# Stream order and weight plan in the second half of a hybrid HGRN2 and sliding-window attention layer

A Trainium2 kernel in Tile, reviewed for correctness before it was run.

## The reference

~~~python
import math
import numpy as np
import jax
import jax.numpy as jnp
from jax import lax
D_MODEL = 1024
BATCH = 1
SEQ = 512
DEPTH = 2
EXPAND = 2
MIX_WIDTH = EXPAND * D_MODEL
HG_WIDTH = MIX_WIDTH // 2
HG_HEAD_DIM = 128
HG_HEADS = HG_WIDTH // HG_HEAD_DIM
HG_CHUNK = 64
ATT_WIDTH = MIX_WIDTH - HG_WIDTH
ATT_HEAD_DIM = 64
ATT_HEADS = ATT_WIDTH // ATT_HEAD_DIM
ATT_KV_HEADS = max(1, ATT_HEADS // 8)
ATT_GROUP = ATT_HEADS // ATT_KV_HEADS
KV_WIDTH = ATT_KV_HEADS * ATT_HEAD_DIM
WINDOW = 128
ATT_BLOCK = 128
ATT_SCALE = 1.0 / math.sqrt(ATT_HEAD_DIM)
ROPE_THETA = 10000.0
NORM_EPS = 1e-6
NEG_INF = -1e30
LB_FLOOR = 1e-20
SPLIT_SIZES = (HG_WIDTH, HG_WIDTH, HG_WIDTH, HG_WIDTH, ATT_WIDTH, KV_WIDTH, KV_WIDTH, ATT_WIDTH)
IN_WIDTH = int(sum(SPLIT_SIZES))
SPLIT_POINTS = tuple(int(v) for v in np.cumsum(SPLIT_SIZES)[:-1])
kernel_name = "hymba_hgrn2_swa_sink_hybrid"
def rms_norm(x, g):
    xf = x.astype(jnp.float32)
    y = xf * lax.rsqrt(jnp.mean(xf * xf, axis=-1, keepdims=True) + NORM_EPS)
    return (y * g.astype(jnp.float32)).astype(x.dtype)
def rotary(x, pos):
    half = x.shape[-1] // 2
    inv_freq = ROPE_THETA ** (-jnp.arange(half, dtype=jnp.float32) / half)
    ang = pos.astype(jnp.float32)[:, None] * inv_freq[None, :]
    cos = jnp.cos(ang)[None, :, None, :]
    sin = jnp.sin(ang)[None, :, None, :]
    xf = x.astype(jnp.float32)
    x1, x2 = xf[..., :half], xf[..., half:]
    return jnp.concatenate([x1 * cos - x2 * sin, x2 * cos + x1 * sin], axis=-1).astype(x.dtype)
def hgrn2(q, f_logit, i, lb):
    B, S, _ = q.shape
    C, H, D = HG_CHUNK, HG_HEADS, HG_HEAD_DIM
    nC = S // C
    lb = lb.astype(jnp.float32)
    qf = jax.nn.silu(q.astype(jnp.float32))
    logf = jnp.logaddexp(jnp.log(jnp.maximum(lb, LB_FLOOR)),
                         jnp.log1p(-lb) + jax.nn.log_sigmoid(f_logit.astype(jnp.float32)))
    k = -jnp.expm1(logf)
    def chunks(t):
        return t.reshape(B, nC, C, H, D).transpose(1, 0, 3, 2, 4)
    qc, kc, vc, gc = chunks(qf), chunks(k), chunks(i.astype(jnp.float32)), chunks(logf)
    bc = jnp.cumsum(gc, axis=3)
    causal = jnp.tril(jnp.ones((C, C), dtype=bool))[None, None, :, :, None]
    def step(state, xs):
        qch, kch, vch, b = xs
        b_last = b[:, :, C - 1:C, :]
        diff = b[:, :, :, None, :] - b[:, :, None, :, :]
        decay = jnp.where(causal, jnp.exp(jnp.where(causal, diff, 0.0)), 0.0)
        scores = jnp.einsum('bhtd,bhsd,bhtsd->bhts', qch, kch, decay)
        o = jnp.einsum('bhts,bhsv->bhtv', scores, vch)
        o = o + jnp.einsum('bhtd,bhdv->bhtv', qch * jnp.exp(b), state)
        state = jnp.exp(b_last[:, :, 0, :])[..., None] * state + \
            jnp.einsum('bhsd,bhsv->bhdv', kch * jnp.exp(b_last - b), vch)
        return state, o
    s0 = jnp.zeros((B, H, D, D), dtype=jnp.float32)
    _, o = lax.scan(step, s0, (qc, kc, vc, bc))
    return o.transpose(1, 0, 3, 2, 4).reshape(B, S, H, D)
def sliding_window_attention(q, k, v, sinks):
    B, S = q.shape[0], q.shape[1]
    L, KV, G, D = ATT_BLOCK, ATT_KV_HEADS, ATT_GROUP, ATT_HEAD_DIM
    nB = S // L
    qb = q.reshape(B, nB, L, KV, G, D)
    kb = k.reshape(B, nB, L, KV, D)
    vb = v.reshape(B, nB, L, KV, D)
    k_prev = jnp.concatenate([jnp.zeros_like(kb[:, :1]), kb[:, :-1]], axis=1)
    v_prev = jnp.concatenate([jnp.zeros_like(vb[:, :1]), vb[:, :-1]], axis=1)
    kw = jnp.concatenate([k_prev, kb], axis=2)
    vw = jnp.concatenate([v_prev, vb], axis=2)
    s = jnp.einsum('bnqkgd,bnskd->bnkgqs', qb, kw).astype(jnp.float32) * ATT_SCALE
    qpos = jnp.arange(L)[:, None] + L
    kpos = jnp.arange(2 * L)[None, :]
    diff = qpos - kpos
    band = (diff >= 0) & (diff < WINDOW)
    key_exists = (jnp.arange(nB)[:, None] * L - L + jnp.arange(2 * L)[None, :]) >= 0
    mask = band[None, :, :] & key_exists[:, None, :]
    s = jnp.where(mask[None, :, None, None, :, :], s, NEG_INF)
    sink = jnp.broadcast_to(sinks.astype(jnp.float32).reshape(KV, G)[None, None, :, :, None, None],
                            s.shape[:-1] + (1,))
    p = jax.nn.softmax(jnp.concatenate([s, sink], axis=-1), axis=-1)[..., :-1]
    o = jnp.einsum('bnkgqs,bnskd->bnqkgd', p.astype(v.dtype), vw)
    return o.reshape(B, S, KV * G * D)
def hybrid_layer(x, w_in, w_out, g_pre, g_post, lb, g_head, sinks):
    B, S, _ = x.shape
    h = rms_norm(x, g_pre)
    proj = jnp.einsum('bsd,de->bse', h, w_in)
    q_h, f_h, i_h, z_h, q_a, k_a, v_a, z_a = jnp.split(proj, SPLIT_POINTS, axis=-1)
    o_h = hgrn2(q_h, f_h, i_h, lb)
    o_h = rms_norm(o_h, g_head).reshape(B, S, HG_WIDTH).astype(z_h.dtype) * jax.nn.silu(z_h)
    pos = jnp.arange(S)
    q_a = rotary(q_a.reshape(B, S, ATT_HEADS, ATT_HEAD_DIM), pos)
    k_a = rotary(k_a.reshape(B, S, ATT_KV_HEADS, ATT_HEAD_DIM), pos)
    v_a = v_a.reshape(B, S, ATT_KV_HEADS, ATT_HEAD_DIM)
    o_a = sliding_window_attention(q_a, k_a, v_a, sinks).astype(z_a.dtype) * jax.nn.silu(z_a)
    y = jnp.einsum('bse,ed->bsd', jnp.concatenate([o_h, o_a], axis=-1), w_out)
    return x + rms_norm(y, g_post)
def setup_inputs(seed: int = 0) -> dict:
    key = jax.random.key(seed)
    ks = jax.random.split(key, 9)
    x = jax.random.normal(ks[0], (BATCH, SEQ, D_MODEL), dtype=jnp.float32)
    w_in = jax.random.normal(ks[1], (DEPTH, D_MODEL, IN_WIDTH), dtype=jnp.float32) * D_MODEL ** -0.5
    w_out = jax.random.normal(ks[2], (DEPTH, MIX_WIDTH, D_MODEL), dtype=jnp.float32) * MIX_WIDTH ** -0.5
    g_pre = 1.0 + 0.05 * jax.random.normal(ks[3], (DEPTH, D_MODEL), dtype=jnp.float32)
    g_post = 1.0 + 0.05 * jax.random.normal(ks[4], (DEPTH, D_MODEL), dtype=jnp.float32)
    lb_param = 0.1 * jax.random.normal(ks[5], (DEPTH, HG_WIDTH), dtype=jnp.float32)
    g_head = 1.0 + 0.05 * jax.random.normal(ks[6], (DEPTH, HG_HEAD_DIM), dtype=jnp.float32)
    sinks = jax.random.normal(ks[7], (DEPTH, ATT_HEADS), dtype=jnp.float32)
    return {"x": x, "w_in": w_in, "w_out": w_out, "g_pre": g_pre, "g_post": g_post,
            "lb_param": lb_param, "g_head": g_head, "sinks": sinks}
def reference(x, w_in, w_out, g_pre, g_post, lb_param, g_head, sinks):
    p = jax.nn.softmax(lb_param.astype(jnp.float32), axis=0)
    lower_bounds = jnp.cumsum(p, axis=0) - p[0:1]
    for l in range(DEPTH):
        x = hybrid_layer(x, w_in[l], w_out[l], g_pre[l], g_post[l], lower_bounds[l], g_head[l], sinks[l])
    return x
_drawn_inputs = setup_inputs
def setup_inputs(seed=0):
    import zlib
    import numpy as np
    out = dict(_drawn_inputs(seed))
    spreads = {}
    factors = {'lb_param': 7.75, 'sinks': 4.523}
    for name, (base, spread) in spreads.items():
        noise = np.random.default_rng([zlib.crc32(name.encode()), seed]).standard_normal(out[name].shape)
        drawn = base * np.exp(spread * noise) if base else spread * noise
        out[name] = jnp.asarray(drawn.astype(out[name].dtype))
    for name, factor in factors.items():
        out[name] = (out[name] * factor).astype(out[name].dtype)
    return out
~~~

## The kernel before

This version deadlocked:

~~~text
DeadlockException: Deadlock detected!
Tile q_3969 (needed by I-3970, InstActivation from kernel.py::379) is waiting for a slot of tag 'q' (without tag= or offset=, a tile's tag is its name) of pool 'big' (bufs=6); all of that tag's slots are held by q_2155, q_2194, q_2641, q_2725, q_3424, q_3504.
Tile pj_4117 (needed by I-4118, InstMatmult from kernel.py::161) is waiting for a slot of tag 'pj' (without tag= or offset=, a tile's tag is its name) of pool 'ps' (bufs=2); all of that tag's slots are held by pj_3944, pj_4028.
Tile whi_4167 (needed by I-4169, InstTensorCopy from kernel.py::151) is waiting for a slot of tag 'whi' (without tag= or offset=, a tile's tag is its name) of pool 'wp' (bufs=9); all of that tag's slots are held by whi_3865, whi_3871, whi_3908, whi_3914, whi_3973, whi_3979, whi_4057, whi_4063, whi_4161.
Tile raw_4185 (needed by I-4186, InstDMACopy from kernel.py::139) is waiting for a slot of tag 'raw' (without tag= or offset=, a tile's tag is its name) of pool 'wp' (bufs=3); all of that tag's slots are held by raw_4061, raw_4159, raw_4165.
If the tiles on a line above must be live at the same time, raise bufs= for their tag or give some of them another tag.
  line 638, in kernel: with tile.TileContext(nc) as tc:
~~~

~~~python
from contextlib import ExitStack
import numpy as np
import concourse.bass as bass
import concourse.tile as tile
from concourse import mybir
from concourse._compat import with_exitstack
F32 = mybir.dt.float32
F32R = mybir.dt.float32r
U8 = mybir.dt.uint8
AF = mybir.ActivationFunctionType
ALU = mybir.AluOpType
AX = mybir.AxisListType
D_MODEL = 1024
SEQ = 512
DEPTH = 2
NT = SEQ // 128
KT = D_MODEL // 128
HEADS = 8
ATT_HEADS = 16
SCALE = 1.0 / np.sqrt(64.0)
EPS = 1e-6
NEG = -1e30
FLOOR = 1e-20
NSLAB = 12
QA, IV, FQ, ZA, ZH = 0, 2, 4, 8, 10
W_BUFS = 9
RAW_BUFS = 3
def merge(*streams):
    live = [[g, 0.0, float(total)] for g, total in streams]
    while live:
        s = min(live, key=lambda e: e[1] / e[2])
        try:
            s[1] += next(s[0]) or 1.0
        except StopIteration:
            live.remove(s)
def chain(*gens):
    for g in gens:
        yield from g
def drain(g):
    for _ in g:
        pass
@with_exitstack
def hybrid_kernel(ctx: ExitStack, tc: tile.TileContext, x, wkv, win, wout, g_pre, g_post, lbp, ghead, sinks,
                  ident_c, cos_f, sin_f, cos_t, sin_t, amask_c, bmask_c, m4_c, m8_c, m16_c, out):
    nc = tc.nc
    P = 128
    const = ctx.enter_context(tc.tile_pool(name="const", bufs=1))
    wp = ctx.enter_context(tc.tile_pool(name="wp", bufs=W_BUFS))
    hp = ctx.enter_context(tc.tile_pool(name="hp", bufs=1))
    big = ctx.enter_context(tc.tile_pool(name="big", bufs=1))
    tp = ctx.enter_context(tc.tile_pool(name="tp", bufs=2))
    sm = ctx.enter_context(tc.tile_pool(name="sm", bufs=4))
    ps = ctx.enter_context(tc.tile_pool(name="ps", bufs=2, space=bass.MemoryType.PSUM))
    dr = ctx.enter_context(tc.tile_pool(name="dr", bufs=1, space=bass.MemoryType.DRAM))
    def pj():
        return ps.tile([P, 512], F32, tag="pj", name="pj", bufs=2)
    def sc():
        return ps.tile([P, 512], F32, tag="sc", name="sc", bufs=4)
    def ac():
        return ps.tile([P, 512], F32, tag="ac", name="ac", bufs=2)
    def tmp(i, dt=F32, shape=(P, 512), bufs=None):
        return tp.tile(list(shape), dt, tag=f"t{i}", name=f"t{i}", bufs=bufs or 2)
    def const_tile(src, shape, dt, name):
        t = const.tile(shape, dt, name=name)
        nc.sync.dma_start(t, src)
        return t
    ident = const_tile(ident_c, [P, P], F32, "ident")
    amask = const_tile(amask_c, [P, P], U8, "amask")
    bmask = const_tile(bmask_c, [P, P], U8, "bmask")
    lmask = {4: const_tile(m4_c, [P, 64], U8, "m4"), 8: const_tile(m8_c, [P, 64], U8, "m8"),
             16: const_tile(m16_c, [P, 64], U8, "m16")}
    kcos = const_tile(cos_t, [P, NT, 32], F32, "kcos")
    ksin = const_tile(sin_t, [P, NT, 32], F32, "ksin")
    neg = const.tile([P, 1], F32, name="neg")
    nc.vector.memset(neg, NEG)
    mhalf = const.tile([P, 4], F32, name="mhalf")
    nc.vector.memset(mhalf, -0.5)
    gh = const_tile(ghead.rearrange("l d -> d l"), [P, DEPTH], F32, "gh")
    snk = const.tile([P, DEPTH, ATT_HEADS], F32, name="snk")
    nc.sync.dma_start(snk, sinks.rearrange("l h -> (l h)").partition_broadcast(P))
    nsnk = const.tile([P, DEPTH, ATT_HEADS], F32, name="nsnk")
    nc.vector.tensor_scalar(nsnk, snk, -1.0, None, op0=ALU.mult)
    a_tiles = [const.tile([P, 512], F32, name=f"a_st{i}") for i in range(2)]
    for t in a_tiles:
        nc.gpsimd.memset(t, 0.0)
    lp = const_tile(lbp.rearrange("p l h -> p (l h)"), [P, DEPTH * HEADS], F32, "lp")
    lpv = lp.rearrange("p (l h) -> p l h", l=DEPTH)
    mx = const.tile([P, HEADS], F32, name="lb_mx")
    nc.vector.tensor_tensor(mx, lpv[:, 0], lpv[:, 1], op=ALU.max)
    le = const.tile([P, DEPTH, HEADS], F32, name="lb_e")
    for l in range(DEPTH):
        nc.vector.tensor_tensor(le[:, l], lpv[:, l], mx, op=ALU.subtract)
    nc.scalar.activation(le, le, AF.Exp)
    den0 = const.tile([P, HEADS], F32, name="lb_den")
    nc.vector.tensor_tensor(den0, le[:, 0], le[:, 1], op=ALU.add)
    nc.vector.reciprocal(den0, den0)
    for l in range(DEPTH):
        nc.vector.tensor_tensor(le[:, l], le[:, l], den0, op=ALU.mult)
    lb = const.tile([P, DEPTH, HEADS], F32, name="lb")
    nc.vector.tensor_tensor(lb[:, 0], le[:, 0], le[:, 0], op=ALU.subtract)
    nc.vector.tensor_tensor(lb[:, 1], le[:, 0], le[:, 1], op=ALU.add)
    nc.vector.tensor_tensor(lb[:, 1], lb[:, 1], le[:, 0], op=ALU.subtract)
    lb_a = const.tile([P, DEPTH, HEADS], F32, name="lb_a")
    nc.vector.tensor_scalar(lb_a, lb, -1.0, 1.0, op0=ALU.mult, op1=ALU.add)
    lb_b = const.tile([P, DEPTH, HEADS], F32, name="lb_b")
    nc.vector.tensor_scalar(lb_b, lb, FLOOR, None, op0=ALU.max)
    lb_c = const.tile([P, DEPTH, HEADS], F32, name="lb_c")
    nc.vector.tensor_tensor(lb_c, lb, lb_b, op=ALU.subtract)
    x_mid = dr.tile([SEQ, D_MODEL], F32, name="x_mid")
    pieces = []
    slab_first = {}
    def plan(key, srcs):
        slab_first[key] = (len(pieces), len(srcs))
        pieces.extend(srcs)
    def plan_in(l, s):
        plan(("in", l, s), [win[l, s, k * P:(k + 1) * P, :] for k in range(KT)])
    def plan_out(l, part, ch):
        base = {"h0": 0, "h1": 4, "a0": 8, "a1": 12}[part]
        plan(("out", l, part, ch), [wout[l, ch, (base + k) * P:(base + k + 1) * P, :] for k in range(4)])
    ORDER = ["kv", QA, QA + 1, IV, FQ, IV + 1, FQ + 1, ZA, "a0", FQ + 2, ZA + 1, FQ + 3, "a1", ZH, "h0", ZH + 1, "h1"]
    for l in range(DEPTH):
        for s in ORDER:
            if s == "kv":
                plan(("kv", l), [wkv[l, k * P:(k + 1) * P, :] for k in range(KT)])
            elif isinstance(s, int):
                plan_in(l, s)
            else:
                for ch in range(2):
                    plan_out(l, s, ch)
    raws = {}
    conv = {}
    state = {"raw": 0, "conv": 0}
    def w_load(n):
        while state["raw"] < min(n, len(pieces)):
            i = state["raw"]
            src = pieces[i]
            t = wp.tile([P, 512], F32, tag="raw", name="raw", bufs=RAW_BUFS)
            v = t[:, 0:src.shape[1]]
            nc.sync.dma_start(v, src)
            raws[i] = v
            state["raw"] += 1
    def w_conv(n):
        w_load(n)
        while state["conv"] < min(n, len(pieces)):
            i = state["conv"]
            w_load(i + RAW_BUFS)
            v = raws.pop(i)
            c = v.shape[1]
            hi = wp.tile([P, 512], F32R, tag="whi", name="whi")[:, 0:c]
            lo = wp.tile([P, 512], F32R, tag="wlo", name="wlo")[:, 0:c]
            nc.scalar.copy(hi, v)
            nc.vector.tensor_tensor(lo, v, hi.bitcast(F32), op=ALU.subtract)
            conv[i] = (hi, lo)
            state["conv"] += 1
    def slab(key):
        first, n = slab_first[key]
        w_conv(first + n)
        got = [conv.pop(first + j) for j in range(n)]
        return got, first + n
    def mm3(o, sta, mov, start, stop):
        nc.tensor.matmul(o, lhsT=sta[1], rhs=mov[0], start=start, stop=False)
        nc.tensor.matmul(o, lhsT=sta[0], rhs=mov[1], start=False, stop=False)
        nc.tensor.matmul(o, lhsT=sta[0], rhs=mov[0], start=False, stop=stop)
    def proj_tok(key, ops, ncol, evac, order=range(NT)):
        w, nxt = slab(key)
        n = len(w)
        for j, tt in enumerate(order):
            o = pj()[:, 0:ncol]
            for k in range(n):
                mm3(o, ops(k, tt), w[k], k == 0, k == n - 1)
            evac(tt, o)
            w_conv(nxt + (j + 1) * 2)
            yield n * 0.65
    def proj_feat(key, hT, evac):
        w, nxt = slab(key)
        n = len(w)
        for m in range(4):
            o = pj()
            cs = slice(m * P, (m + 1) * P)
            for k in range(n):
                mm3(o, (w[k][0][:, cs], w[k][1][:, cs]), (hT[0][:, k, :], hT[1][:, k, :]), k == 0, k == n - 1)
            evac(m, o)
            w_conv(nxt + (m + 1) * 2)
            yield n * 0.65
    def split_psum(hi, lo, src):
        nc.scalar.copy(hi, src)
        nc.vector.tensor_tensor(lo, src, hi.bitcast(F32), op=ALU.subtract)
    def rstd_of(ss, n, width, tagname):
        t = sm.tile([P, n], F32, tag=tagname, name=tagname)
        nc.gpsimd.tensor_scalar(t, ss, 1.0 / width, EPS, op0=ALU.mult, op1=ALU.add)
        r = sm.tile([P, n], F32, tag=tagname + "r", name=tagname + "r")
        nc.gpsimd.tensor_tensor(r, t, mhalf[:, 0:n], op=ALU.pow)
        return r
    def halves(i, dt=F32):
        return [tmp(i, dt), tmp(i + 1, dt)]
    def load_g(g):
        t = halves(2)
        for c in range(2):
            nc.sync.dma_start(t[c], g[c * 512:(c + 1) * 512].partition_broadcast(P))
        return t
    def pre_norm(tt, xt, g, hT):
        ss = sm.tile([P, 2], F32, tag="ss", name="ss")
        for c in range(2):
            junk = tmp(6)
            nc.scalar.activation(junk, xt[c], AF.Square, accum_out=ss[:, c:c + 1])
        s1 = sm.tile([P, 1], F32, tag="s1", name="s1")
        nc.vector.tensor_tensor(s1, ss[:, 0:1], ss[:, 1:2], op=ALU.add)
        r = rstd_of(s1, 1, D_MODEL, "rn")
        for c in range(2):
            xn = tmp(4 + c)
            nc.vector.scalar_tensor_tensor(xn, xt[c], r, g[c], op0=ALU.mult, op1=ALU.mult)
            o = sc()
            for j in range(4):
                nc.tensor.transpose(o[:, j * P:(j + 1) * P], xn[:, j * P:(j + 1) * P], ident)
            ov = o.rearrange("p (k t) -> p k t", k=4)
            sl = (slice(None), slice(4 * c, 4 * c + 4), slice(tt * P, (tt + 1) * P))
            split_psum(hT[0][sl], hT[1][sl], ov)
    def new_hT():
        return (hp.tile([P, KT, SEQ], F32R, tag="hhi", name="hhi"), hp.tile([P, KT, SEQ], F32R, tag="hlo", name="hlo"))
    def layer(l, hT, last):
        hops = lambda k, tt: (hT[0][:, k, tt * P:(tt + 1) * P], hT[1][:, k, tt * P:(tt + 1) * P])
        cosf = big.tile([P, 512], F32, tag="q", name="cosf", bufs=6)
        sinf = big.tile([P, 512], F32, tag="q", name="sinf", bufs=6)
        nc.sync.dma_start(cosf, cos_f)
        nc.sync.dma_start(sinf, sin_f)
        kst = [(big.tile([P, 512], F32R, tag="fk", name="ksth", bufs=6), big.tile([P, 512], F32R, tag="fk", name="kstl", bufs=6))
               for _ in range(2)]
        vst = [big.tile([P, NT, P], F32R, tag="fk", name="vst", bufs=6) for _ in range(2)]
        def kv_evac(tt, o):
            raw = tmp(4, shape=(P, 256))
            nc.scalar.copy(raw, o)
            k4 = raw[:, 0:128].rearrange("p (v d) -> p v d", v=2)
            x1, x2 = k4[:, :, 0:32], k4[:, :, 32:64]
            cb = kcos[:, tt, :].unsqueeze(1).broadcast_to([P, 2, 32])
            sb = ksin[:, tt, :].unsqueeze(1).broadcast_to([P, 2, 32])
            kk = tmp(5, shape=(P, 2, P))
            m = sm.tile([P, 4, 2, 32], F32, tag="km", name="km", bufs=1)
            nc.gpsimd.tensor_tensor(m[:, 0], x1, cb, op=ALU.mult)
            nc.gpsimd.tensor_tensor(m[:, 1], x2, sb, op=ALU.mult)
            nc.gpsimd.tensor_tensor(m[:, 2], x2, cb, op=ALU.mult)
            nc.gpsimd.tensor_tensor(m[:, 3], x1, sb, op=ALU.mult)
            nc.gpsimd.tensor_tensor(kk[:, :, 0:32], m[:, 0], m[:, 1], op=ALU.subtract)
            nc.gpsimd.tensor_tensor(kk[:, :, 32:64], m[:, 2], m[:, 3], op=ALU.add)
            nc.scalar.copy(kk[:, :, 64:128], kk[:, :, 0:64])
            kt = sc()
            for v in range(2):
                nc.tensor.transpose(kt[:, v * P:(v + 1) * P], kk[:, v, :], ident)
            for v in range(2):
                ts_ = slice(tt * P, (tt + 1) * P)
                split_psum(kst[v][0][:, ts_], kst[v][1][:, ts_], kt[:, v * P:(v + 1) * P])
                vr = raw[:, 128 + 64 * v:192 + 64 * v]
                nc.scalar.copy(vst[v][:, tt, 0:64], vr)
                nc.vector.tensor_tensor(vst[v][:, tt, 64:128], vr, vst[v][:, tt, 0:64].bitcast(F32), op=ALU.subtract)
        qs = {}
        def qa_stream(s):
            hold = {}
            def evac(m, o):
                if m % 2 == 0:
                    hold["t0"], hold["t3"] = tmp(0), tmp(3)
                    nc.vector.tensor_tensor(hold["t0"], o, cosf, op=ALU.mult)
                    nc.vector.tensor_tensor(hold["t3"], o, sinf, op=ALU.mult)
                    return
                g = 2 * s + m // 2
                t0, t3 = hold["t0"], hold["t3"]
                t1, t2 = tmp(1), tmp(2)
                nc.vector.tensor_tensor(t1, o, sinf, op=ALU.mult)
                nc.vector.tensor_tensor(t2, o, cosf, op=ALU.mult)
                nc.gpsimd.tensor_tensor(t0, t0, t1, op=ALU.subtract)
                nc.gpsimd.tensor_tensor(t2, t2, t3, op=ALU.add)
                st = big.tile([P, 4, 512], F32R, tag="b8", name="qs", bufs=2)
                for i, r in ((0, t0), (1, t2)):
                    h, lo = tmp(4, F32R), tmp(5, F32R)
                    nc.scalar.copy(h, r)
                    nc.vector.tensor_tensor(lo, r, h.bitcast(F32), op=ALU.subtract)
                    for part, src in ((0, h), (1, lo)):
                        row = 64 * part + 32 * i
                        for hh in range(4):
                            nc.sync.dma_start(st[row:row + 32, hh, :].bitcast(F32), src[32 * hh:32 * hh + 32, :].bitcast(F32))
                qs[g] = st
            yield from proj_feat(("in", l, QA + s), hT, evac)
        oa = [big.tile([P, 512], F32, tag="oy", name="oa", bufs=12) for _ in range(8)]
        am4 = amask.unsqueeze(1).broadcast_to([P, 4, P])
        am2 = amask.unsqueeze(1).broadcast_to([P, 2, P])
        def attention(g):
            v = g // 2
            q = qs[g]
            hs = slice(4 * g, 4 * g + 4)
            for n in range(NT):
                t_ = slice(n * P, (n + 1) * P)
                mx_ = sm.tile([P, 4], F32, tag="mx", name="mx")
                cur = []
                if n == 0:
                    S = sc()
                    for h in range(4):
                        for p in range(2):
                            nc.tensor.matmul(S[:, h * P:(h + 1) * P], lhsT=q[:, h, t_], rhs=kst[v][p][:, 0:P],
                                             start=(h == 0 and p == 0), stop=(h == 3 and p == 1))
                    Sv = S.rearrange("p (h s) -> p h s", h=4)
                    nc.vector.copy_predicated(Sv, am4, neg.unsqueeze(2).broadcast_to([P, 4, P]))
                    nc.vector.tensor_reduce(mx_, Sv, axis=AX.X, op=ALU.max)
                    cur = [Sv[:, h, :] for h in range(4)]
                else:
                    for hp_ in range(2):
                        S = sc()
                        for h in range(2):
                            for p in range(2):
                                nc.tensor.matmul(S[:, h * 256:(h + 1) * 256], lhsT=q[:, 2 * hp_ + h, t_],
                                                 rhs=kst[v][p][:, (n - 1) * P:(n + 1) * P],
                                                 start=(h == 0 and p == 0), stop=(h == 1 and p == 1))
                        Sv = S.rearrange("p (h s) -> p h s", h=2)
                        nc.vector.copy_predicated(Sv[:, :, P:2 * P], am2, Sv[:, :, 0:P])
                        nc.vector.tensor_reduce(mx_[:, 2 * hp_:2 * hp_ + 2], Sv[:, :, P:2 * P], axis=AX.X, op=ALU.max)
                        cur += [Sv[:, h, P:2 * P] for h in range(2)]
                negm = sm.tile([P, 4], F32, tag="negm", name="negm")
                nc.vector.scalar_tensor_tensor(negm, mx_, -SCALE, nsnk[:, l, hs], op0=ALU.mult, op1=ALU.min)
                ds_ = sm.tile([P, 4], F32, tag="ds", name="ds")
                nc.vector.tensor_tensor(ds_, snk[:, l, hs], negm, op=ALU.add)
                pt = tmp(0)
                sums = sm.tile([P, 4], F32, tag="sums", name="sums")
                for h in range(4):
                    nc.scalar.activation(pt[:, h * P:(h + 1) * P], cur[h], AF.Exp, bias=negm[:, h:h + 1], scale=SCALE,
                                         accum_out=sums[:, h:h + 1])
                es = sm.tile([P, 4], F32, tag="es", name="es")
                nc.scalar.activation(es, ds_, AF.Exp)
                nc.vector.tensor_tensor(sums, sums, es, op=ALU.add)
                nc.vector.reciprocal(sums, sums)
                pv = pt.rearrange("p (h s) -> p h s", h=4)
                nc.vector.tensor_tensor(pv, pv, sums.unsqueeze(2).broadcast_to([P, 4, P]), op=ALU.mult)
                T = sc()
                for h in range(4):
                    nc.tensor.transpose(T[:, h * P:(h + 1) * P], pt[:, h * P:(h + 1) * P], ident)
                th, tl = tmp(1, F32R), tmp(2, F32R)
                split_psum(th, tl, T)
                U = ac()
                if n == 0:
                    terms = [(n, th), (n, tl)]
                else:
                    terms = []
                    for i, src in ((0, th), (1, tl)):
                        for which in range(2):
                            d = tmp(3 + 2 * i + which, F32R)
                            sg = -1 if which == 0 else 1
                            nc.gpsimd.affine_select(out=d.rearrange("p (h t) -> p h t", h=4),
                                                    in_=src.bitcast(F32).rearrange("p (h t) -> p h t", h=4),
                                                    pattern=[[0, 4], [-sg, P]], compare_op=ALU.is_ge, fill=0.0,
                                                    base=-which, channel_multiplier=sg)
                            terms.append((n - which, d))
                for i, (blk, d) in enumerate(terms):
                    nc.tensor.matmul(U, lhsT=vst[v][:, blk, :], rhs=d, start=(i == 0), stop=(i == len(terms) - 1))
                ul = tmp(7)
                nc.scalar.copy(ul[0:64, :], U[64:128, :])
                Uv = U.rearrange("p (a b t) -> p a b t", a=2, b=2)
                lv = ul.rearrange("p (a b t) -> p a b t", a=2, b=2)
                for b in range(2):
                    for a in range(2):
                        nc.vector.tensor_tensor(oa[2 * g + a][64 * b:64 * b + 64, t_], Uv[0:64, a, b, :], lv[0:64, a, b, :], op=ALU.add)
                yield 1.0
        vt = {}
        def iv_stream(s):
            def evac(tt, o):
                t = big.tile([P, 512], F32, tag="v", name="vt", bufs=8)
                nc.scalar.copy(t, o)
                vt[s, tt] = t
            yield from proj_tok(("in", l, IV + s), hops, 512, evac)
        fT, kT, qT = {}, {}, {}
        def fq_stream(p):
            def evac(m, o):
                h = 2 * p + m % 2
                if m < 2:
                    f = big.tile([P, 512], F32, tag="fk", name="f", bufs=6)
                    k = big.tile([P, 512], F32, tag="fk", name="k", bufs=6)
                    nc.scalar.activation(f, o, AF.Sigmoid)
                    nc.scalar.activation(k, o, AF.Sigmoid, scale=-1.0)
                    nc.vector.tensor_scalar(f, f, lb_a[:, l, h:h + 1], lb_b[:, l, h:h + 1], op0=ALU.mult, op1=ALU.add)
                    nc.gpsimd.tensor_scalar(k, k, lb_a[:, l, h:h + 1], lb_c[:, l, h:h + 1], op0=ALU.mult, op1=ALU.add)
                    fT[h], kT[h] = f, k
                else:
                    q = big.tile([P, 512], F32, tag="q", name="q", bufs=6)
                    nc.scalar.activation(q, o, AF.Silu)
                    qT[h] = q
            yield from proj_feat(("in", l, FQ + p), hT, evac)
        on = {}
        def hgrn(h):
            f, k, q = fT.pop(h), kT.pop(h), qT.pop(h)
            A = a_tiles[h % 2]
            f4 = f.rearrange("p (b j) -> p b j", j=4)
            k4 = k.rearrange("p (b j) -> p b j", j=4)
            q4 = q.rearrange("p (b j) -> p b j", j=4)
            e, re = tmp(0), tmp(1)
            e4 = e.rearrange("p (b j) -> p b j", j=4)
            re4 = re.rearrange("p (b j) -> p b j", j=4)
            nc.vector.tensor_scalar(e4[:, :, 1], f4[:, :, 2], 1e-10, None, op0=ALU.max)
            nc.vector.tensor_scalar(e4[:, :, 2], f4[:, :, 2], 1e10, 1.0, op0=ALU.mult, op1=ALU.min)
            nc.vector.tensor_tensor(e4[:, :, 0], e4[:, :, 1], f4[:, :, 1], op=ALU.mult)
            nc.vector.tensor_tensor(e4[:, :, 3], e4[:, :, 2], f4[:, :, 3], op=ALU.mult)
            nc.vector.reciprocal(re, e)
            qb, kb = tmp(2), tmp(3)
            qb4 = qb.rearrange("p (b j) -> p b j", j=4)
            kb4 = kb.rearrange("p (b j) -> p b j", j=4)
            nc.vector.tensor_tensor(qb4[:, :, 0:2], q4[:, :, 0:2], re4[:, :, 0:2], op=ALU.mult)
            nc.vector.tensor_tensor(qb4[:, :, 2:4], q4[:, :, 2:4], e4[:, :, 2:4], op=ALU.mult)
            nc.vector.tensor_tensor(kb4[:, :, 0:2], k4[:, :, 0:2], e4[:, :, 0:2], op=ALU.mult)
            nc.vector.tensor_tensor(kb4[:, :, 2:4], k4[:, :, 2:4], re4[:, :, 2:4], op=ALU.mult)
            LB = sc()
            for n in range(NT):
                c = slice(n * P, (n + 1) * P)
                nc.tensor.matmul(LB[:, c], lhsT=kb[:, c], rhs=qb[:, c], start=True, stop=True)
            nc.vector.copy_predicated(A.rearrange("p (n t) -> p n t", n=NT), bmask.unsqueeze(1).broadcast_to([P, NT, P]),
                                      LB.rearrange("p (n t) -> p n t", n=NT))
            yield 6.2
            pp = tmp(6)
            p4 = pp.rearrange("p (b j) -> p b j", j=4)
            w23 = sm.tile([P, P], F32, tag="w23", name="w23", bufs=2)
            s0 = sm.tile([P, P], F32, tag="s0", name="s0", bufs=2)
            nc.vector.tensor_tensor(p4[:, :, 1], f4[:, :, 0], f4[:, :, 1], op=ALU.mult)
            nc.vector.tensor_tensor(w23, f4[:, :, 2], f4[:, :, 3], op=ALU.mult)
            nc.vector.tensor_tensor(p4[:, :, 2], p4[:, :, 1], f4[:, :, 2], op=ALU.mult)
            nc.vector.tensor_tensor(p4[:, :, 3], p4[:, :, 1], w23, op=ALU.mult)
            qp, ks = tmp(4), tmp(5)
            qp4 = qp.rearrange("p (b j) -> p b j", j=4)
            ks4 = ks.rearrange("p (b j) -> p b j", j=4)
            nc.vector.tensor_tensor(qp4[:, :, 1:4], q4[:, :, 1:4], p4[:, :, 1:4], op=ALU.mult)
            nc.gpsimd.tensor_tensor(qp4[:, :, 0], q4[:, :, 0], f4[:, :, 0], op=ALU.mult)
            nc.gpsimd.tensor_tensor(s0, f4[:, :, 1], w23, op=ALU.mult)
            nc.scalar.copy(ks4[:, :, 3], k4[:, :, 3])
            nc.gpsimd.tensor_tensor(ks4[:, :, 2], k4[:, :, 2], f4[:, :, 3], op=ALU.mult)
            nc.gpsimd.tensor_tensor(ks4[:, :, 1], k4[:, :, 1], w23, op=ALU.mult)
            nc.gpsimd.tensor_tensor(ks4[:, :, 0], k4[:, :, 0], s0, op=ALU.mult)
            tot = p4[:, :, 3]
            yield 1.5
            lev = None
            for hh in (4, 8, 16, 32, 64):
                nb = SEQ // (2 * hh)
                qv = qp.rearrange("p (b two j) -> p b two j", two=2, j=hh)
                kv_ = ks.rearrange("p (b two j) -> p b two j", two=2, j=hh)
                if hh <= 16:
                    L = sc()
                    per = nb // NT
                    for n in range(NT):
                        nc.tensor.matmul(L[:, n * 64:(n + 1) * 64], lhsT=ks[:, n * P:(n + 1) * P],
                                         rhs=qv[:, n * per:(n + 1) * per, 1, :], start=True, stop=True)
                    Av = A.rearrange("p (n b two j) -> p n b two j", n=NT, two=2, j=hh)[:, :, :, 1, :]
                    mv = lmask[hh].rearrange("p (b j) -> p b j", j=hh).unsqueeze(1).broadcast_to([P, NT, per, hh])
                    nc.vector.copy_predicated(Av, mv, L[:, 0:256].rearrange("p (n b j) -> p n b j", n=NT, j=hh))
                elif hh == 32:
                    L = sc()
                    for n in range(NT):
                        for b in range(2):
                            o_ = n * P + 64 * b
                            nc.tensor.matmul(L[64 * b:64 * b + 32, n * 32:(n + 1) * 32], lhsT=ks[:, o_:o_ + 32],
                                             rhs=qp[:, o_ + 32:o_ + 64], start=True, stop=True)
                    Av = A.rearrange("p (n t) -> p n t", n=NT)
                    for b in range(2):
                        nc.scalar.copy(Av[64 * b:64 * b + 32, :, 64 * b + 32:64 * b + 64],
                                       L[64 * b:64 * b + 32, 0:128].rearrange("p (n t) -> p n t", n=NT))
                else:
                    L = sc()
                    for n in range(NT):
                        o_ = n * P
                        nc.tensor.matmul(L[0:64, n * 64:(n + 1) * 64], lhsT=ks[:, o_:o_ + 64],
                                         rhs=qp[:, o_ + 64:o_ + 128], start=True, stop=True)
                    nc.scalar.copy(A.rearrange("p (n t) -> p n t", n=NT)[0:64, :, 64:128],
                                   L[0:64, 0:256].rearrange("p (n t) -> p n t", n=NT))
                tv = tot.rearrange("p (b two) -> p b two", two=2)
                nc.vector.tensor_tensor(qv[:, :, 1, :], qv[:, :, 1, :], tv[:, :, 0].unsqueeze(2).broadcast_to([P, nb, hh]), op=ALU.mult)
                nc.gpsimd.tensor_tensor(kv_[:, :, 0, :], kv_[:, :, 0, :], tv[:, :, 1].unsqueeze(2).broadcast_to([P, nb, hh]), op=ALU.mult)
                t2 = sm.tile([P, nb], F32, tag=f"tot{hh}", name=f"tot{hh}", bufs=2)
                nc.vector.tensor_tensor(t2, tv[:, :, 0], tv[:, :, 1], op=ALU.mult)
                tot = t2
                yield 1.0
            KP = sc()
            for n in range(NT - 1):
                nc.tensor.transpose(KP[:, n * P:(n + 1) * P], ks[:, n * P:(n + 1) * P], ident)
            kst_ = tmp(7)
            nc.scalar.copy(kst_[:, 0:384], KP[:, 0:384])
            vs = [vt[h // 4, n][:, (h % 4) * P:(h % 4 + 1) * P] for n in range(NT)]
            SU = ac()
            for n in range(NT - 1):
                nc.tensor.matmul(SU[:, n * P:(n + 1) * P], lhsT=kst_[:, n * P:(n + 1) * P], rhs=vs[n], start=True, stop=True)
            st = sm.tile([P, 3, P], F32, tag="st", name="st", bufs=2)
            nc.scalar.copy(st[:, 0], SU[:, 0:P])
            for n in range(1, NT - 1):
                nc.vector.scalar_tensor_tensor(st[:, n], st[:, n - 1], tot[:, n:n + 1], SU[:, n * P:(n + 1) * P],
                                               op0=ALU.mult, op1=ALU.add)
            O = ac()
            for n in range(NT):
                c = slice(n * P, (n + 1) * P)
                nc.tensor.matmul(O[:, c], lhsT=A[:, c], rhs=vs[n], start=(n == 0), stop=False)
            for n in range(1, NT):
                c = slice(n * P, (n + 1) * P)
                nc.tensor.matmul(O[:, c], lhsT=qp[:, c], rhs=st[:, n - 1], start=False, stop=(n == NT - 1))
            Ov = O.rearrange("p (n t) -> p n t", n=NT)
            sq = tmp(0)
            nc.scalar.activation(sq, O, AF.Square)
            ss = sm.tile([P, 4], F32, tag="hss", name="hss")
            nc.vector.tensor_reduce(ss, sq.rearrange("p (n t) -> p n t", n=NT), axis=AX.X, op=ALU.add)
            r = rstd_of(ss, 4, P, "hr")
            nc.vector.tensor_tensor(q.rearrange("p (n t) -> p n t", n=NT), Ov, r.unsqueeze(2).broadcast_to([P, NT, P]), op=ALU.mult)
            on[h] = q
            yield 3.0
        ops_t = {}
        def za_stream(s):
            hi = big.tile([P, 4, 512], F32R, tag="b8", name="ohi", bufs=2)
            lo = big.tile([P, 4, 512], F32R, tag="b8", name="olo", bufs=2)
            def evac(m, o):
                z, g = tp.tile([P, 512], F32, tag="z0", name="z0"), tp.tile([P, 512], F32, tag="z1", name="z1", bufs=1)
                nc.scalar.activation(z, o, AF.Silu)
                nc.vector.tensor_tensor(g, z, oa[4 * s + m], op=ALU.mult)
                nc.scalar.copy(hi[:, m, :], g)
                nc.vector.tensor_tensor(lo[:, m, :], g, hi[:, m, :].bitcast(F32), op=ALU.subtract)
            ops_t["a", s] = (hi, lo)
            yield from proj_feat(("in", l, ZA + s), hT, evac)
        def zh_stream(s):
            hi = big.tile([P, 4, 512], F32R, tag="b8", name="ohi", bufs=2)
            lo = big.tile([P, 4, 512], F32R, tag="b8", name="olo", bufs=2)
            def evac(tt, o):
                z, g = tp.tile([P, 512], F32, tag="z0", name="z0"), tp.tile([P, 512], F32, tag="z1", name="z1", bufs=1)
                nc.scalar.activation(z, o, AF.Silu)
                t_ = slice(tt * P, (tt + 1) * P)
                for j in range(4):
                    nc.vector.tensor_tensor(g[:, j * P:(j + 1) * P], z[:, j * P:(j + 1) * P], on[4 * s + j][:, t_], op=ALU.mult)
                T = sc()
                for j in range(4):
                    nc.tensor.transpose(T[:, j * P:(j + 1) * P], g[:, j * P:(j + 1) * P], ident)
                Tv = T.rearrange("p (j t) -> p j t", j=4)
                nc.scalar.activation(hi[:, :, t_], Tv, AF.Copy, scale=gh[:, l:l + 1])
                nc.vector.scalar_tensor_tensor(lo[:, :, t_], Tv, gh[:, l:l + 1], hi[:, :, t_].bitcast(F32), op0=ALU.mult, op1=ALU.subtract)
            ops_t["h", s] = (hi, lo)
            yield from proj_tok(("in", l, ZH + s), hops, 512, evac)
        yt = {}
        def wo_stream(b, s, final=None):
            hi, lo = ops_t[b, s]
            ops = lambda k, tt: (hi[:, k, tt * P:(tt + 1) * P], lo[:, k, tt * P:(tt + 1) * P])
            for ch in range(2):
                def evac(tt, o):
                    if (b, s) == ("a", 0):
                        yt[tt, ch] = big.tile([P, 512], F32, tag="oy", name="y", bufs=12)
                        nc.scalar.copy(yt[tt, ch], o)
                    else:
                        nc.vector.tensor_tensor(yt[tt, ch], o, yt[tt, ch], op=ALU.add)
                    if final is not None and ch == 1:
                        final(tt)
                yield from proj_tok(("out", l, f"{b}{s}", ch), ops, 512, evac)
        hT2 = {}
        def final(tt):
            if tt == 0:
                hT2["gpost"] = load_g(g_post[l])
                if not last:
                    hT2["gpre"] = load_g(g_pre[l + 1])
                    hT2["h"] = new_hT()
            src = x if l == 0 else x_mid
            xt = halves(0)
            for c in range(2):
                nc.sync.dma_start(xt[c], src[tt * P:(tt + 1) * P, c * 512:(c + 1) * 512])
            ss = sm.tile([P, 2], F32, tag="ss", name="ss")
            for c in range(2):
                junk = tmp(6)
                nc.scalar.activation(junk, yt[tt, c], AF.Square, accum_out=ss[:, c:c + 1])
            s1 = sm.tile([P, 1], F32, tag="s1", name="s1")
            nc.vector.tensor_tensor(s1, ss[:, 0:1], ss[:, 1:2], op=ALU.add)
            r = rstd_of(s1, 1, D_MODEL, "rn")
            for c in range(2):
                y = yt[tt, c]
                nc.vector.scalar_tensor_tensor(y, y, r, hT2["gpost"][c], op0=ALU.mult, op1=ALU.mult)
                nc.vector.tensor_tensor(xt[c], xt[c], y, op=ALU.add)
                dst = out if last else x_mid
                nc.sync.dma_start(dst[tt * P:(tt + 1) * P, c * 512:(c + 1) * 512], xt[c])
            if not last:
                pre_norm(tt, xt, hT2["gpre"], hT2["h"])
        drain(proj_tok(("kv", l), hops, 256, kv_evac))
        drain(qa_stream(0))
        merge((chain(attention(0), attention(1)), 8), (qa_stream(1), 21))
        merge((chain(attention(2), attention(3)), 8), (iv_stream(0), 21))
        drain(fq_stream(0))
        hg = lambda a: (chain(hgrn(a), hgrn(a + 1)), 32)
        merge(hg(0), (chain(iv_stream(1), fq_stream(1)), 42))
        merge(hg(2), (chain(za_stream(0), wo_stream_lazy("a", 0, wo_stream, ops_t), fq_stream(2)), 62))
        merge(hg(4), (chain(za_stream(1), fq_stream(3)), 42))
        merge(hg(6), (chain(wo_stream_lazy("a", 1, wo_stream, ops_t), zh_stream(0), wo_stream_lazy("h", 0, wo_stream, ops_t)), 62))
        drain(zh_stream(1))
        drain(wo_stream("h", 1, final))
        return hT2.get("h")
    def wo_stream_lazy(b, s, f, ops_t):
        yield from f(b, s)
    w_load(RAW_BUFS)
    gpre = load_g(g_pre[0])
    hT = new_hT()
    for tt in range(NT):
        xt = halves(0)
        for c in range(2):
            nc.sync.dma_start(xt[c], x[tt * P:(tt + 1) * P, c * 512:(c + 1) * 512])
        pre_norm(tt, xt, gpre, hT)
    for l in range(DEPTH):
        hT = layer(l, hT, l == DEPTH - 1)
def _tables():
    half = 32
    inv = np.float32(10000.0) ** (-np.arange(half, dtype=np.float32) / np.float32(half))
    ang = np.arange(SEQ, dtype=np.float32)[:, None] * inv[None, :].astype(np.float32)
    c, s = np.cos(ang).astype(np.float32), np.sin(ang).astype(np.float32)
    cf = np.ascontiguousarray(np.tile(c.T, (4, 1)))
    sf = np.ascontiguousarray(np.tile(s.T, (4, 1)))
    ct = np.ascontiguousarray(c.reshape(NT, 128, half).transpose(1, 0, 2))
    st = np.ascontiguousarray(s.reshape(NT, 128, half).transpose(1, 0, 2))
    i = np.arange(128)
    am = (i[None, :] > i[:, None]).astype(np.uint8)
    bm = ((i[:, None] // 4 == i[None, :] // 4) & (i[:, None] <= i[None, :])).astype(np.uint8)
    lm = []
    for h in (4, 8, 16):
        t = i.reshape(-1, 2, h)[:, 1, :].reshape(-1)
        lm.append(((i[:, None] // (2 * h) == t[None, :] // (2 * h)) & (i[:, None] % (2 * h) < h)).astype(np.uint8))
    return [np.eye(128, dtype=np.float32), cf, sf, ct, st, am, bm] + lm
def _layout(inp):
    x = np.ascontiguousarray(inp["x"].reshape(SEQ, D_MODEL))
    w = inp["w_in"]
    q_h, f_h, i_h, z_h = (w[:, :, j * 1024:(j + 1) * 1024] for j in range(4))
    q_a, k_a, v_a, z_a = w[:, :, 4096:5120], w[:, :, 5120:5248], w[:, :, 5248:5376], w[:, :, 5376:6400]
    wkv = np.ascontiguousarray(np.concatenate([k_a, v_a], axis=2))
    qa = q_a.reshape(DEPTH, D_MODEL, 4, 4, 2, 32).transpose(0, 1, 2, 4, 3, 5).reshape(DEPTH, D_MODEL, 1024)
    fq = np.stack([f_h.reshape(DEPTH, D_MODEL, 4, 256), q_h.reshape(DEPTH, D_MODEL, 4, 256)], axis=3).reshape(DEPTH, D_MODEL, 2048)
    win = np.concatenate([qa, i_h, fq, z_a, z_h], axis=2)
    win = np.ascontiguousarray(win.reshape(DEPTH, D_MODEL, NSLAB, 512).transpose(0, 2, 1, 3))
    wout = np.ascontiguousarray(inp["w_out"].reshape(DEPTH, 2048, 2, 512).transpose(0, 2, 1, 3))
    lbp = np.ascontiguousarray(inp["lb_param"].reshape(DEPTH, HEADS, 128).transpose(2, 0, 1))
    return [x, wkv, win, wout, inp["g_pre"], inp["g_post"], lbp, inp["g_head"], inp["sinks"]]
def kernel(**inputs):
    import concourse.bacc as _bacc
    from concourse.bass_utils import run_bass_kernel_spmd as _run
    inputs = {k: np.ascontiguousarray(v) for k, v in inputs.items()}
    nc = _bacc.Bacc("TRN2", target_bir_lowering=False, num_devices=1)
    names = ["x", "wkv", "win", "wout", "g_pre", "g_post", "lbp", "g_head", "sinks",
             "ident", "cos_f", "sin_f", "cos_t", "sin_t", "amask", "bmask", "m4", "m8", "m16"]
    arrays, args = {}, []
    for name, a in zip(names, _layout(inputs) + _tables()):
        a = np.ascontiguousarray(a)
        arrays[f"in_{name}_dram"] = a
        args.append(nc.dram_tensor(f"in_{name}_dram", a.shape, mybir.dt.from_np(a.dtype), kind="ExternalInput").ap())
    args.append(nc.dram_tensor("out_0_dram", (SEQ, D_MODEL), F32, kind="ExternalOutput").ap())
    with tile.TileContext(nc) as tc:
        hybrid_kernel(tc, *args)
    r = _run(nc, [arrays], core_ids=[0])
    return r.results[0]["out_0_dram"].reshape(1, SEQ, D_MODEL)
~~~

## The change

The layer interleaves recurrent heads with projection streams so that TensorE stays busy while VectorE and ScalarE work on the heads. The change moves the second attention output projection and the first `zh_stream` ahead of `fq_stream(3)`, beside heads 4 and 5. The first four normalised heads are then consumed before the last two query tiles are produced. The weight plan `ORDER` follows the new sequence so that prefetch keeps matching use, and heads 6 and 7 run beside the `h0` output projection.

~~~diff
--- before.py
+++ after.py
@@ -116,9 +116,9 @@
         plan(("in", l, s), [win[l, s, k * P:(k + 1) * P, :] for k in range(KT)])
     def plan_out(l, part, ch):
         base = {"h0": 0, "h1": 4, "a0": 8, "a1": 12}[part]
         plan(("out", l, part, ch), [wout[l, ch, (base + k) * P:(base + k + 1) * P, :] for k in range(4)])
-    ORDER = ["kv", QA, QA + 1, IV, FQ, IV + 1, FQ + 1, ZA, "a0", FQ + 2, ZA + 1, FQ + 3, "a1", ZH, "h0", ZH + 1, "h1"]
+    ORDER = ["kv", QA, QA + 1, IV, FQ, IV + 1, FQ + 1, ZA, "a0", FQ + 2, ZA + 1, "a1", ZH, FQ + 3, "h0", ZH + 1, "h1"]
     for l in range(DEPTH):
         for s in ORDER:
             if s == "kv":
                 plan(("kv", l), [wkv[l, k * P:(k + 1) * P, :] for k in range(KT)])
@@ -574,10 +574,10 @@
         drain(fq_stream(0))
         hg = lambda a: (chain(hgrn(a), hgrn(a + 1)), 32)
         merge(hg(0), (chain(iv_stream(1), fq_stream(1)), 42))
         merge(hg(2), (chain(za_stream(0), wo_stream_lazy("a", 0, wo_stream, ops_t), fq_stream(2)), 62))
-        merge(hg(4), (chain(za_stream(1), fq_stream(3)), 42))
-        merge(hg(6), (chain(wo_stream_lazy("a", 1, wo_stream, ops_t), zh_stream(0), wo_stream_lazy("h", 0, wo_stream, ops_t)), 62))
+        merge(hg(4), (chain(za_stream(1), wo_stream_lazy("a", 1, wo_stream, ops_t), zh_stream(0), fq_stream(3)), 82))
+        merge(hg(6), (wo_stream_lazy("h", 0, wo_stream, ops_t), 21))
         drain(zh_stream(1))
         drain(wo_stream("h", 1, final))
         return hT2.get("h")
     def wo_stream_lazy(b, s, f, ops_t):
~~~

## The check

The check is the build for the chip, then a run in the instruction-level simulator with its race detector on. The run must end, and the outputs must be finite and agree with the reference within bounds. The ways it can end:

A. it passes
B. a data race: two accesses to the same memory (SBUF, PSUM or DRAM) that nothing orders, a PSUM bank conflict among them
C. a semaphore race: a wait that different increments can meet, or an increment or clear that is not ordered with a wait and can change what the wait sees
D. deadlock or hang: instructions wait on each other for ever, whether the build finds the cycle, the simulator stops, or the run times out
E. NaN or inf turns up in an output or on the way
F. wrong values: finite, but they differ from the reference by more than the check allows
G. a read of memory that was never written or still holds another tile's data, or an access out of bounds
H. the build refuses the kernel: no space, an operand or instruction that the hardware rules do not allow, or a check of the builder such as low-precision accumulation
I. the chip stops the program with an error

## The review, before the run

**Tag `q`, 6 slots.** This is the tag named first in the old report. Its tiles are `cosf`, `sinf` and q0 to q7, and `on[h] = q` keeps each q until `zh_stream` reads it. q0 to q3 fill the four spare slots, and q4 and q5 take the slots of the tables after `qa_stream(1)`. q6 and q7 need two of q0 to q3. The last readers of those are the `on[4 * s + j][:, t_]` multiplies of `zh_stream(0)`. The chain is now `za_stream(1)`, a1, `zh_stream(0)`, `fq_stream(3)`, so every such read precedes q6. The next layer's `cosf` and `sinf` find the other two slots free.

**Python order.** `zh_stream(0)` needs `on[0..3]`, which are set by the end of `merge(hg(2), …)`. `hgrn(6)` pops `fT[6]` and `qT[6]`, and `fq_stream(3)` completes inside `merge(hg(4), …)`. `ops_t["h", 0]` exists before the h0 stream starts. Safe.

**Tag `b8`, 2 slots.** The pairs run za0, za1, zh0, zh1. Each is fully read by its own `wo_stream` before the next pair is first written: a0 before za1, a1 before zh0, h0 before zh1. Safe.

**Tag `fk`, 6 slots.** f6 and k6 replace f3 and k3, which are finished. f7 and k7 replace f4 and k4. `hgrn(4)` stops reading those after its second yield, at 7.7 of 32. `fq_stream(3)` starts near 62.4 of 82. Safe.

**Tag `oy`, 12 slots.** Eight `oa` tiles leave four slots. `za_stream(0)` frees four more before the eight y tiles of a0. a1 and h0 add in place. `v` has eight tiles for eight slots.

**Weights.** `ORDER` reads FQ+2, ZA+1, a1, ZH, FQ+3, h0, ZH+1, h1, which is exactly the call order. Prefetch asks for up to 8 pieces beyond the current slab against 9 `whi` slots. Those conversions wait on matmuls that do not depend on them. `raw` has the same shape. No cycle.

**Least trusted place: `qs` in `b8` during `merge((chain(attention(0), attention(1)), 8), (qa_stream(1), 21))`.** qs[2] is first written after two steps of `attention(0)`, while qs[0] still has readers at n=2 and n=3. The `h` tiles hold both `t4` slots until their DMAs run, which blocks the `d` tile of n=2. But qs[0] is read only by the score matmuls. Those need `sc` slots, which come free through the exponentials. The n=3 scores can therefore run, qs[0] is released, and the DMAs go. The old report shows layer 0 passing this point, and layer 1 has the same order.

**Final phase.** `gpost` and `gpre` fill both slots of `t2` and `t3`, but `final` and `pre_norm` use only t0, t1, t4, t5 and t6. The new `hhi` and `hlo` wait for `zh_stream(1)`, the last reader of the old ones. `x_mid` is a pool tile, so its write and later read are ordered.

**Space.** Summing the pools gives about 207.2 KiB per partition. The Trainium skill's SBUF page leaves about 208 KiB, so this is tight but fits, and the change adds no tile. PSUM is 2+4+2 = 8 banks.

**PSUM bits.** `O` and `S` set start only on their first matmul, and later disjoint columns overwrite clear bits, as the PSUM page of the Trainium skill describes. The groups that restart inside one bank are single matmuls.

**Values.** The rope layout, the prev/current band merge, the sink term, the doubling levels and the state recurrence all match the reference. Moving a1 and h0 does not change the order of the y sums. Column 0 of `pp` is unwritten but never read. `A` is zeroed once, and each head rewrites the same cells.

What remains is risk in code beyond the old stopping point that the report does not cover.

A 82%, B 2%, C 1%, D 7%, E 1%, F 3%, G 1%, H 2%, I 1%

Forecast: A

## The result

The version passed the check.

## Why

**What the earlier run decides.** The version before stopped with `q_3969` waiting for tag `q`, all six slots held by tiles also named `q`. Each layer makes eight `q` tiles, plus `cosf` and `sinf` under the same tag. The holders fit q0 to q5 from `fq_stream(0)`, `fq_stream(1)` and `fq_stream(2)`, and the waiter fits q6, the first `q` of `fq_stream(3)`.

In the old code order, q0 to q5 come first, q6 is asked for beside heads 4 and 5, and `zh_stream(0)` comes later, beside heads 6 and 7. `on[h] = q` keeps q0 to q3 live until the `on[4 * s + j][:, t_]` multiplies of `zh_stream(0)`. So the waiter stood between the holders and the reads that would release them.

`zh_stream(0)` could not run early. It needs `pj`, which has two slots first written in code order, and the report shows both held. `pj_3944` and `q_3969` are 25 numbers apart, which fits one tile plus the 24 matmuls (8 × 3) of one `proj_feat` group. Its evacuation is then the waiting `InstActivation`. The `whi` and `raw` lines look like the same stall further back.

**What holds now.** The chain is `za_stream(1)`, a1, `zh_stream(0)`, `fq_stream(3)`. Every read of q0 to q3 precedes q6 in code order, and none needs q6. q6 and q7 take two of the four freed slots. The other two serve the next layer's `cosf` and `sinf`.

**The plan had to move too.** `ORDER` now reads `ZA + 1, "a1", ZH, FQ + 3, "h0"`, matching the calls. With the old `ORDER`, the prefetch inside `za_stream(1)` would convert the eight `FQ + 3` pieces before any of a1's. Those would hold eight of nine `whi` slots until `fq_stream(3)`. The four pieces of a1's first slab would share one slot, and each is needed for all four token tiles, so the build should deadlock again (not run). Placing `FQ + 3` between a1 and `ZH` in both places would bring back the old `q` wait (not run).

**`b8`, two slots.** The pairs za1, zh0, zh1 are each read by their own `wo_stream` before the next pair is first written: a1 before zh0, h0 before zh1. Moving `zh_stream(0)` ahead of a1 would have asked for a third and fourth slot while a1's operands were still unread (not run).

**`fk`, six slots.** `fq_stream(3)` now starts after three streams of 20.8, at 62.4 of 82, about 0.76. `hgrn(4)` ends near 15.7 of 32, about 0.49. f7 and k7 can therefore replace f4 and k4.

**Values.** y is still summed a0, a1, h0, h1, so the move changes no addition order.

**Not settled.** The pass covers the rotary layout, masks, decay levels and norms as a whole, not one by one. The two edits were run only together. The report prints no slot times, so the margins in `whi`, `raw` and SBUF space are not shown.

## On a chip

The Trainium skill's page on ScalarE activation LUTs measures `exp` off by up to 165 ULP, and the kernel leans on `Exp`, `Sigmoid` and `Silu`. Whether the `F32R` high and low parts split and multiply on the chip as they do in the simulator rests on nothing shown. No run on a chip is shown, and neither is any timing.

## The review in hindsight

The forecast was right. The step that decided it was the count on tag `q`: ten tiles per layer in six slots, with the last readers of q0 to q3 placed in `zh_stream(0)`, and then the check that the new chain puts all those reads before q6. Checking `ORDER` against the call order closed the second half of the same change.

The review also looked past the old stopping point, at `b8`, `fk` and `oy`, and used the old report to clear the first layer's attention phase.

There is one real weakness. "Summing the pools gives about 207.2 KiB per partition" stands against a limit of about 208 KiB with no terms printed, so a reader cannot check the closest margin in the review. It could have added to "the change adds no tile" that the earlier version's report names slot waits and no lack of space.

"`raw` has the same shape" is likewise asserted without a count, though the pass bears it out.

## What to carry to other kernels

When a tile is kept alive under another name, as `on[h] = q` does, find its last reader and check that this reader comes before the first tile of the same tag that needs its slot, or that it can run without that tile and the work behind it. A deadlock report that lists several tags can have one root: place the waiter between the holders and the reads that release them, and see whether the other lines follow from it. When streams are reordered and a prefetch plan runs beside them, move the plan in the same change and compare both lists entry by entry.
